# A change to a kernel

A Trainium2 kernel in raw Bass. Each change is traced through the code before it is run; then its result is given, and at the end why.

## The inputs

From the reference program:

~~~python
D_MODEL = 1024
BATCH = 1
SEQ = 256
DEPTH = 2
DEC_BATCH = 8
DEC_SEQ = 8
PAST_LEN = 256
PAGE_SIZE = 128
N_RET_LAYERS = DEPTH // 2
N_MOBA_LAYERS = DEPTH - N_RET_LAYERS
RET_HEADS = 4
RET_DK = D_MODEL // RET_HEADS
RET_DV = 2 * RET_DK
RET_VW = RET_HEADS * RET_DV
RET_CHUNK = 128
ROPE_BASE = 10000.0
MOBA_HEADS = 8
MOBA_HD = D_MODEL // MOBA_HEADS
MOBA_W = MOBA_HEADS * MOBA_HD
MOBA_BLOCK = 256
MOBA_TOPK = 3
MOBA_Q_BLOCK = 64
REL_BUCKETS = 32
REL_MAX_DIST = 128
EPS = 1e-6
kernel_name = "yoco_retention_moba_step"
_drawn_inputs = setup_inputs
def setup_inputs(seed: int = 0) -> dict:
    key = jax.random.key(seed)
    ks = jax.random.split(key, 20)
    n_pages = PAST_LEN // PAGE_SIZE
    n_used = DEC_BATCH * n_pages
    n_phys = n_used + n_used // 4
    def nrm(k, shape, scale):
        return jax.random.normal(k, shape, jnp.float32) * scale
    def gain(k, shape):
        return 1.0 + 0.02 * jax.random.normal(k, shape, jnp.float32)
    ret_in_w = 2 * RET_HEADS * RET_DK + 2 * RET_VW
    return {
        "x_prompt": nrm(ks[0], (BATCH, SEQ, D_MODEL), 1.0),
        "x_sample": nrm(ks[1], (DEC_BATCH, DEC_SEQ, D_MODEL), 1.0),
        "state_ret": nrm(ks[2], (N_RET_LAYERS, DEC_BATCH, RET_HEADS, RET_DK, RET_DV), RET_DK ** -0.5),
        "cache_k": nrm(ks[3], (n_phys, PAGE_SIZE, MOBA_HEADS, MOBA_HD), 1.0),
        "cache_v": nrm(ks[4], (n_phys, PAGE_SIZE, MOBA_HEADS, MOBA_HD), 1.0),
        "page_table": jax.random.permutation(ks[5], n_phys)[:n_used].reshape(DEC_BATCH, n_pages).astype(jnp.int32),
        "ret_norm_w": gain(ks[6], (N_RET_LAYERS, D_MODEL)),
        "ret_w_in": nrm(ks[7], (N_RET_LAYERS, D_MODEL, ret_in_w), D_MODEL ** -0.5),
        "ret_gn_w": gain(ks[8], (N_RET_LAYERS, RET_HEADS, RET_DV)),
        "ret_w_out": nrm(ks[9], (N_RET_LAYERS, RET_VW, D_MODEL), RET_VW ** -0.5),
        "kv_norm_w": gain(ks[10], (D_MODEL,)),
        "w_kv": nrm(ks[11], (D_MODEL, 2 * MOBA_W), D_MODEL ** -0.5),
        "k_norm_w": gain(ks[12], (MOBA_HD,)),
        "moba_norm_w": gain(ks[13], (N_MOBA_LAYERS, D_MODEL)),
        "moba_w_in": nrm(ks[14], (N_MOBA_LAYERS, D_MODEL, 2 * MOBA_W), D_MODEL ** -0.5),
        "q_norm_w": gain(ks[15], (N_MOBA_LAYERS, MOBA_HD)),
        "moba_w_out": nrm(ks[16], (N_MOBA_LAYERS, MOBA_W, D_MODEL), MOBA_W ** -0.5),
        "rel_bias": nrm(ks[17], (REL_BUCKETS, MOBA_HEADS), 0.5),
    }
def setup_inputs(seed=0):
    import zlib
    import numpy as np
    out = dict(_drawn_inputs(seed))
    spreads = {}
    factors = {'ret_gn_w': 5.472,
     'kv_norm_w': 2.907,
     'k_norm_w': 3.073,
     'moba_norm_w': 8.0,
     'q_norm_w': 8.0}
    for name, (base, spread) in spreads.items():
        noise = np.random.default_rng([zlib.crc32(name.encode()), seed]).standard_normal(out[name].shape)
        drawn = base * np.exp(spread * noise) if base else spread * noise
        out[name] = __import__('jax').numpy.asarray(drawn.astype(out[name].dtype))
    for name, factor in factors.items():
        out[name] = (out[name] * factor).astype(out[name].dtype)
    return out
~~~

## The kernel

This version passes the check below. Parts that the changes do not touch are left out, as marked.

~~~python
import math
from contextlib import ExitStack
import numpy as np
import concourse.bass as bass
from concourse import mybir
F32 = mybir.dt.float32
F32R = mybir.dt.float32r
I32 = mybir.dt.int32
ALU = mybir.AluOpType
ACT = mybir.ActivationFunctionType
AX = mybir.AxisListType
P = 128
D = 1024
KT = D // P
TP, TS = 256, 64
T = TP + TS
NSEQ, NEW = 8, 8
RH, DK, DV = 4, 256, 512
MH, HD = 8, 128
PAST, PAGE = 256, 128
NPG = PAST // PAGE
EPS = 1e-6
MASKED = -1e30
BUCKETS, MAX_DIST = 32, 128
CW = 2048
RAW = 3
NST = 8
NCP = 4
FAR = PAST + NEW - 1
LINE = 392
TOK = [(0, P), (P, P), (TP, TS)]
FIRST_K = (2, 3, 0, 1, 4, 5, 6, 7)
PAIRED = ("rv", "mk", "mv", "mo")
TILES = {"rq": 2, "rk": 2, "rv": 3, "rg": 2, "ro": 2, "mq": 2, "mk": 3, "mv": 3, "mg": 2, "mo": 3}
LOG_DECAY = [math.log1p(-(2.0 ** (-5 - h))) for h in range(RH)]
C_COS, C_SIN = 0, T
C_DS = 2 * T
C_QD = C_DS + RH * TS
C_KDP = C_QD + RH * TS
C_KDS = C_KDP + 2 * RH
C_SB = C_KDS + RH
C_DT = C_SB
C_N = C_DT + RH * TP
def shape_constants():
    half = DK // 2
    inv = np.float32(10000.0) ** (-np.arange(half, dtype=np.float32) / half)
    pos = np.concatenate([np.arange(TP), PAST + np.tile(np.arange(NEW), NSEQ)]).astype(np.float32)
# ... lines 48 to 56 left out
    same = (t[:, None] // NEW == t[None, :] // NEW) & (t[None, :] >= t[:, None])
# ... lines 58 to 74 left out
def kp_banks(n):
    return (6, 7) if n % 2 else (3, 4)
def sb_bank(pair):
    return (6, 3, 5, 5)[pair]
def xr_bank(n):
    return (3, 3, 3, 4, 3, 4)[n]
def tile_order(kind, a, b):
    return (2, 0, 1) if (kind, a, b) == ("mo", 1, 1) else tuple(range(TILES[kind]))
def make_schedule():
    chunks, steps, use, used = [], [], {}, [0] * 8
    def fill(bank, *key):
        use[(*key, bank)] = used[bank]
        used[bank] += 1
    tiles, tile_bank = [0], {}
    def chunk(kind, a, b, gaps):
# ... lines 90 to 119 left out
        steps.append(("ENDCHUNK", c))
    banks = {"RP": (3,), "KT": (3, 4), "SC": (5,), "OP": (6, 7), "SF": (3, 4), "FX": (5,), "XC": (), "UP": (6, 7, 3, 4), "SS": (5,), "SR": (), "SG": (), "SM": (),
             "GNA": (), "US": (), "SH": (), "BT": (6,), "NORM": (7,), "QS": (), "QSS": (7,), "QR": (), "KP": (), "KS": (),
             "KX": (6, 7), "SN": (4,), "MB": (), "SE": (), "SA": (), "SD": (), "SB": (), "PV": (), "YC": (), "YT": (5,), "PG": (), "YA": (), "YB": (),
             "A": (3,), "B": (4,), "C": (6,), "W": (), "SQ": (), "NS": (), "RMS": (), "ME": (), "NB": (),
             "ST": (), "PN": (), "QT": (7,), "XR": ()}
    def add(*s):
        for b in banks[s[0]]:
            fill(b, *s)
        if s[0] == "XC" and s[2] == 0:
            fill(5, "UR", s[1])
        if s[0] == "KS" and s[1] % 4 == 0:
            fill(5, "PS", s[1] // 4)
        if s[0] == "KP":
            for b in kp_banks(s[1]):
                fill(b, *s)
        if s[0] == "SB":
            fill(sb_bank(s[1]), *s)
        if s[0] == "XR":
            fill(xr_bank(s[1]), *s)
        if s == ("PV", 0):
            fill(7, "OSM")
        if s == ("NS", 5):
            fill(5, "NORM", 1)
        if s == ("QS", 0):
            fill(5, "QSS")
        steps.append(s)
    def states(h):
        return [[], [("XC", h, 0), ("UP", h, 0)], [("UP", h, 1)], [("XC", h, 1), ("UP", h, 2)], [("UP", h, 3)], [],
                [("FX", h), ("GNA", h), ("SG", h)], [("US", h)], [("SS", h)], [("SR", h), ("SM", h)]]
    for kt in range(KT):
        fill(kt, "X", kt)
    steps.append(("X",))
    steps.append(("NORM", 0))
    for h in range(RH):
        u = states(h - 1) if h else [[]] * 10
        chunk("rq", h, 0, u[0:2] if h else [[("ST", 0)], []])
        chunk("rk", h, 0, u[2:4] if h else [([("RP",)], [("BT",)]), []])
        chunk("rv", h, 0, u[4:7])
        chunk("rv", h, 1, u[7:10])
        chunk("rg", h, 0, [[("KT", h)], [("SC", h)] + ([("SH", h - 1)] if h in (1, 2) else [])])
        chunk("rg", h, 1, [[("OP", h)], [("SF", h)]])
    def halves(g):
        return [(g[2 * n], g[2 * n + 1]) for n in range(len(g) // 2)]
    g = [[] for _ in range(32)]
    for at, step in ((0, ("XC", 3, 0)), (1, ("SH", 2)), (2, ("XC", 3, 1)), (4, ("FX", 3)), (4, ("GNA", 3)), (5, ("SG", 3)),
                     (6, ("SS", 3)), (8, ("SR", 3)), (9, ("SM", 3)), (11, ("SH", 3)), (13, ("UP", 3, 0)), (16, ("UP", 3, 1)),
                     (19, ("UP", 3, 2)), (22, ("UP", 3, 3)), (24, ("US", 3))):
        g[at].append(step)
    for n in range(KT - 1):
        g[18 + 2 * n] += [("SQ", n), ("W", n)]
        if n == 5:
            g[20 + 2 * n].append(("NS", n))
    g[31].append(("NS", KT - 2))
    g[29].append(("MB",))
    g = halves(g)
    for n in range(8):
        chunk("ro", n // 4, n % 4, g[2 * n:2 * n + 2])
    add("W", KT - 1)
    add("SQ", KT - 1)
    mid = [[("NS", KT - 1)]] + [[("ME", n)] + ([("QS", 0)] if n == 5 else []) for n in range(MH - 1)]
    end = [[("RMS",)]] + [[] for _ in range(MH - 1)]
    for kt in range(KT + 1):
        end[1 + (kt + 1) // 2].append(("NB", kt))
    end[6].append(("ST", 1))
    g = [(mid[n], end[n]) for n in range(MH)]
    for c in range(4):
# ... lines 187 to 192 left out
        at = 2 + 3 * n
# ... lines 194 to 210 left out
    for n, at in enumerate((6, 6, 9, 9, 12, 12, 15, 15, 21, 21, 24, 24, 27, 27, 30, 30)):
# ... lines 212 to 224 left out
    for n, at in enumerate((27, 28, 30, 30, 31, 31)):
# ... lines 226 to 236 left out
def build(nc, a):
# ... lines 238 to 240 left out
    with ctx:
        def sb(name, shape, dt=F32, stack=ctx):
            return stack.enter_context(nc.sbuf_tensor(name, shape, dt))
        def sem(name):
            return ctx.enter_context(nc.semaphore(name))
# ... lines 246 to 264 left out
        W_RET, W_KV, W_MOBA, W_GN, W_Q = 0, 8, 16, 24, 40
        ret = ExitStack()
        def rb(name, shape, dt=F32):
            return sb(name, shape, dt, ret)
        st = rb("st", [P, NST, 2 * DV])
        cst = rb("cst", [P, C_SB])
        dt = rb("dt", [P, TP])
        rin = rb("rin", [P, T])
        raw_qk = rb("raw_qk", [P, 2, 2, T])
        qT = rb("qT", [P, 2, T])
        keys = ExitStack()
        kT = sb("kT", [P, 2, T], F32, keys)
        keys.close()
        kT_split = rb("kT_split", [P, 2 * T], F32R)
        qz = rb("qz", [P, 2 * NSEQ * 32 + 16])
        cross = scr.ap().rearrange("p k t -> p (k t)")[:, 4 * T:4 * T + DV]
        values = ExitStack()
        vp = sb("vp", [P, 2, DV], F32, values)
        values.close()
        vp_lo = rb("vp_lo", [P, 2, DV], F32R)
        vp_hi = scr_split[:, 4 * T:4 * T + 2 * DV].rearrange("p (t e) -> p t e", t=2)
        vs = rb("vs", [TS, DV])
        vs_split = rb("vs_split", [P, DV], F32R)
        vs_hi, vs_lo = vs_split[0:TS, :], vs_split[TS:P, :]
        vq = rb("vq", [P, NSEQ // 2, DV], F32R)
        decayed = ExitStack()
        kd = sb("kd", [P, 2, DK], F32, decayed)
        decayed.close()
        kd_lo = rb("kd_lo", [P, 2, DK], F32R)
        kd_hi = kT_split[:, 0:2 * DK].rearrange("p (t k) -> p t k", t=2)
        ks = rb("ks", [TS, DK])
        ks_hi = rb("ks_hi", [TS, DK], F32R)
        ks_lo = rb("ks_lo", [TS, DK], F32R)
        kq = rb("kq", [P, NSEQ // 2, P], F32R)
        gs = rb("gs", [P, 4, T])
        diag = gs.ap().rearrange("p e t -> p (e t)")[:, 0:3 * P].rearrange("p (t i) -> p t i", t=3)
        scores = ExitStack()
        sT = sb("sT", [P, TP], F32, scores)
        scores.close()
        sT_lo = rb("sT_lo", [P, TP], F32R)
        sT_hi = rb("sT_hi", [P, TP], F32R)
        sT_own = rb("sT_own", [P, P])
        s2 = rb("s2", [TS, P])
        s2_hi = rb("s2_hi", [P, P], F32R)
        s2_lo = rb("s2_lo", [TS, P], F32R)
        s2_at = s2.ap().rearrange("p (j x) -> p j x", j=4)
        fin = rb("fin", [P, 2, DV])
        spare = fin.ap().rearrange("p d e -> p (d e)")
        wrow = spare[0:41, 0:P]
        rt = spare[:, 0:2 * T].rearrange("p (n t) -> p n t", n=2)
        hot = spare[0:BUCKETS, 2 * T:2 * T + FAR + 1]
        relb = spare[0:BUCKETS, 2 * T + FAR + 1:2 * T + FAR + 1 + MH]
        line = gs.ap().rearrange("p e t -> p (e t)")[0:MH, 3 * P:3 * P + LINE]
        ret.close()
        moba = ExitStack()
        def mb(name, shape, dt=F32):
            return sb(name, shape, dt, moba)
        cache = mb("cache", [P, NCP, D])
        mkT = mb("mkT", [P, MH, T])
        mqT = mb("mqT", [P, MH, T])
        mvp = mb("mvp", [P, 2, D])
        mvs = mb("mvs", [P, D])
        rows = mb("rows", [P, 3, 512])
        ktc = mb("ktc", [P, 2, MH, P])
        tb = mb("tb", [P, MH, TP])
        bs = mb("bs", [P, 2, PAST + NEW])
# ... lines 331 to 353 left out
        bank = [ctx.enter_context(nc.psum_tensor(f"bank{i}", [P, 512], F32)) for i in range(8)]
        v_rows = nc.dram_tensor("v_rows", (NSEQ, 4, NEW, DV), F32, kind="Internal").ap()
        k_rows = nc.dram_tensor("k_rows", (NSEQ, 4, NEW, DK), F32, kind="Internal").ap()
        one_line = nc.dram_tensor("bias_line", (MH, LINE), F32, kind="Internal").ap()
        scratch = nc.dram_tensor("bias_lines", (P, MH, LINE), F32, kind="Internal").ap()
        x_loaded = [sem(f"x_loaded{t}") for t in range(3)]
        eye_loaded, wrow_loaded, cst_loaded = sem("eye_loaded"), sem("wrow_loaded"), sem("cst_loaded")
        roots_done, diag_done, wcols_done = sem("roots_done"), sem("diag_done"), sem("wcols_done")
        first_w_loaded, second_w_loaded, silu_done = sem("first_w_loaded"), sem("second_w_loaded"), sem("silu_done")
        w_loaded = [sem(f"w_loaded{i}") for i in range(RAW)]
        w_hi_done, w_lo_done, first_lo_done = sem("w_hi_done"), sem("w_lo_done"), sem("first_lo_done")
        bank_full = [sem(f"bank_full{i}") for i in range(8)]
        bank_read = [sem(f"bank_read{i}") for i in range(8)]
        eps_done = sem("eps_done")
        vp_hi_done, vp_lo_done, kd_hi_done, kd_lo_done = sem("vp_hi_done"), sem("vp_lo_done"), sem("kd_hi_done"), sem("kd_lo_done")
        sq_done, sq_sum_done, pair_sum_done = sem("sq_done"), sem("sq_sum_done"), sem("pair_sum_done")
        unsplit_done = sem("unsplit_done")
        x_hi_done, x_lo_done = sem("x_hi_done"), sem("x_lo_done")
        x_rest = [sem(f"x_rest{t}") for t in range(1, 3)]
        wrow_turned, ones_loaded, ret_w_loaded = sem("wrow_turned"), sem("ones_loaded"), sem("ret_w_loaded")
        squares_done, sums_done = sem("squares_done"), sem("sums_done")
        rot_done = sem("rot_done")
        sT_done, sT_hi_done, sT_lo_done = sem("sT_done"), sem("sT_hi_done"), sem("sT_lo_done")
        vs_hi_done, vs_lo_done = sem("vs_hi_done"), sem("vs_lo_done")
        s2_hi_done, s2_lo_done = sem("s2_hi_done"), sem("s2_lo_done")
        ks_hi_done, ks_lo_done = sem("ks_hi_done"), sem("ks_lo_done")
        v_rows_stored, k_rows_stored = sem("v_rows_stored"), sem("k_rows_stored")
        vq_loaded, kq_loaded = sem("vq_loaded"), sem("kq_loaded")
        dt_loaded = sem("dt_loaded")
        qz_done = sem("qz_done")
        gated_done = sem("gated_done")
        y_done, y_hi_done, y_lo_done = sem("y_done"), sem("y_hi_done"), sem("y_lo_done")
        fin_stored = sem("fin_stored")
        st_loaded = [sem(f"st_loaded{i}") for i in range(NST)]
        st_stored = [sem(f"st_stored{i}") for i in range(NST)]
        act_steps, dve_steps, pool_steps = sem("act_steps"), sem("dve_steps"), sem("pool_steps")
        table_loaded, knw_loaded, pages_loaded = sem("table_loaded"), sem("knw_loaded"), sem("pages_loaded")
        line_stored, lines_stored = sem("line_stored"), sem("lines_stored")
        bias_loaded, tb_loaded, bn_done = sem("bias_loaded"), sem("tb_loaded"), sem("bn_done")
        wide_cleared, pads_cleared = sem("wide_cleared"), sem("pads_cleared")
        q_sq_done = sem("q_sq_done")
        cache_loaded = [sem(f"cache_loaded{i}") for i in range(NCP)]
        ks_done = sem("ks_done")
        pv_done = sem("pv_done")
        key_sq_done, key_sum_done, kss_done = sem("key_sq_done"), sem("key_sum_done"), sem("kss_done")
        rows_stored, pair_half = sem("rows_stored"), sem("pair_half")
# ... lines 400 to 407 left out
            def __init__(self, eng, s):
                self.eng, self.s, self.n = eng, s, 0
            def __call__(self, ins):
                ins.then_inc(self.s, 1)
                self.n += 1
            def wait(self):
                self.eng.wait_ge(self.s, self.n)
        def await_free(pe, b, *key):
            if use[(*key, b)]:
                pe.wait_ge(bank_read[b], use[(*key, b)])
        def await_full(eng, b, *key):
            eng.wait_ge(bank_full[b], use[(*key, b)] + 1)
        def await_read(eng, b, *key):
            eng.wait_ge(bank_read[b], use[(*key, b)] + 1)
        def await_lo(eng, c, n):
            if c == 0 and n == 3:
                eng.wait_ge(first_lo_done, 1)
            else:
                eng.wait_ge(w_lo_done, 4 * c + n if c else (2, 1, 3)[n])
        def await_ks(eng, n):
            b = n // 2
            if n < 0:
                return
            if b % 4 == 3:
                await_full(eng, 5, "PS", b // 4)
            else:
                eng.wait_ge(ks_done, b + 1 - (b + 1) // 4)
        def window(n, bb):
            return wide[:, n, 24 * bb:24 * bb + 32]
        def x_pieces(c):
            return KT // 2 if chunks[c][0] in PAIRED else KT
        hi_parts = [s for s in steps if s[0] in ("YA", "PG")]
        lo_parts = [s for s in steps if s[0] in ("YB", "PG")]
        def y_hi(*step):
            return 3 * KT + hi_parts.index(step) + 1
        def y_lo(*step):
            return 3 * KT + lo_parts.index(step) + 1
        def await_ret_over(eng):
            for s in range(RH * NSEQ - NST, RH * NSEQ):
                eng.wait_ge(st_stored[s % NST], 16 * (s // NST + 1))
            eng.wait_ge(fin_stored, 16 * RH)
            eng.wait_ge(y_lo_done, RH)
        def qz_at(d):
            flat = qz[:, 256 * d:256 * d + 272].rearrange("p (g x) -> p g x", x=136)
            return flat[:, :, 0:P].rearrange("p g (j m) -> p g j m", m=32)[:, :, :, 0:NEW]
        def y_now(h):
            return raw_qk.ap().rearrange("p a e t -> p (a e) t") if h == 2 else scr[:, 0:4, :]
        def y_parts(h):
            k0 = 4 * (h % 2)
            hi, lo = (ym_hi, ym_lo) if h < 2 else (xn_hi, xn_lo)
            return hi[:, k0:k0 + 4, 0:T], lo[:, k0:k0 + 4, :]
        def residual(n):
            return cache[0:TOK[n // 2][1], n // 2, 512 * (n % 2):512 * (n % 2) + 512]
        def up_bank(b, d):
            return (6, 7, 3, 4)[2 * (b % 2) + d]
        def tile_use(kind, i):
            c = [k for k, x in enumerate(chunks) if x[0] == kind and (kind not in PAIRED or x[2])][i // TILES[kind]]
            return next((s[3], *s[:3]) for s in steps if s[:3] == ("TILE", c, i % TILES[kind]))
        def await_chunk_used(eng, c):
            if chunks[c][0] in PAIRED and chunks[c][2] == 0:
                eng.wait_ge(pair_half, sum(x[0] in PAIRED and x[2] == 0 for x in chunks[0:c + 1]))
            else:
                await_full(eng, *next((s[3], *s[:3]) for s in steps if s[:3] == ("TILE", c, TILES[chunks[c][0]] - 1)))
# ... lines 471 to 484 left out
        def chunk_view(buf, c, s):
            return buf[:, s, :].rearrange("p (k n) -> p k n", k=x_pieces(c))
# ... lines 487 to 489 left out
        def out_rows(name):
            p, s = a[f"{name}_prompt"], a[f"{name}_sample"]
            if name != "y":
                p, s = p.rearrange("b t h d -> b t (h d)"), s.rearrange("b t h d -> b t (h d)")
            return [p[0, 0:P], p[0, P:TP], s.rearrange("b t d -> (b t) d")]
# ... lines 495 to 497 left out
        def _(sp):
            n_stored = [0]
            skew = MH * LINE - 1
            def store(dst, src):
                sp.dma_start(dst, src).then_inc(stored, 16)
                n_stored[0] += 16
            def load_chunk(c):
                if c >= nchunks:
                    return
                if c >= RAW:
                    await_lo(sp, c - RAW, 2)
                    await_lo(sp, c - RAW, 3)
                to, src = chunk_view(w_raw, c, c % RAW), chunk_source(c)
                sp.dma_start(to, src).then_inc(w_loaded[c % RAW], 16)
            def load_state(s):
                if s >= RH * NSEQ:
                    return
                if s >= NST:
                    sp.wait_ge(st_stored[s % NST], 16 * (s // NST))
                elif s < 3:
                    await_full(sp, KT - 1, "X", KT - 1)
                    sp.wait_ge(roots_done, 2)
                sp.dma_start(st[:, s % NST, :].rearrange("p (k e) -> p k e", k=2),
                             st_dram[s % NSEQ, s // NSEQ]).then_inc(st_loaded[s % NST], 16)
            def store_state(s):
                for d in range(2):
                    await_read(sp, up_bank(s, d), "UP", s // NSEQ, s % NSEQ // 2)
                sp.dma_start(st_out[s % NSEQ, s // NSEQ],
                             st[:, s % NST, :].rearrange("p (k e) -> p k e", k=2)).then_inc(st_stored[s % NST], 16)
            def load_pair(pair):
                load_state(2 * pair)
                load_state(2 * pair + 1)
            def store_pair(pair):
                store_state(2 * pair)
                store_state(2 * pair + 1)
            def load_page(n):
                m, vals = n % 16, n >= 16
                if n >= 16 + NCP:
                    sp.wait_ge(pv_done, n - 15 - NCP)
                elif n >= NCP:
                    await_full(sp, kp_banks(n - NCP)[1], "KP", n - NCP)
                page = sp.value_load(pages[0:1, m:m + 1], min_val=0, max_val=a["cache_k"].shape[0] - 1)
                src = a["cache_v"] if vals else a["cache_k"]
                sp.dma_start(cache[:, n % NCP, :], src[bass.ds(page, 1)].rearrange("o p h d -> p (o h d)"))\
                    .then_inc(cache_loaded[n % NCP], 16)
# ... lines 543 to 559 left out
            for step in steps:
# ... lines 561 to 579 left out
                elif kind == "KT":
                    h = step[1]
                    sp.wait_ge(vs_lo_done, h + 1)
                    if h:
                        sp.wait_ge(vq_loaded, 64 * h)
# ... lines 585 to 588 left out
                elif kind == "SC":
# ... lines 590 to 596 left out
                    if h:
                        await_full(sp, up_bank(1, 1), "UP", h - 1, 3)
                    for q in range(4):
                        sp.dma_start(vq[32 * q:32 * q + 32, :, :].bitcast(F32),
# ... lines 601 to 672 left out
        def _(pe):
            def close(mm, b):
                mm.then_inc(bank_full[b], 1)
            def turn_x(t, c0, m, blocks):
                for kt in blocks:
                    if t == 1 and kt == 3:
                        pe.wait_ge(wcols_done, 1)
                    mm = pe.transpose(bank[kt][:, c0:c0 + m], st[0:m, t, P * kt:P * kt + P], ident[0:m, 0:m])
                    if t == 2:
                        close(mm, kt)
# ... lines 683 to 750 left out
            for step in steps:
                kind = step[0]
                if kind == "X":
                    pe.wait_ge(eps_done, 1)
                    for n in range(5):
                        pe.matmul(bank[7][:, 0:TP], qz[:, 0:P], qz[:, 0:TP], start=True, stop=True)
                    pe.wait_ge(eye_loaded, 16)
                    for t, (c0, m) in enumerate(TOK):
# ... lines 759 to 763 left out
                    for n in range(3):
                        pe.matmul(bank[7][:, 384:512], qz[:, 0:P], qz[:, 0:P], start=True, stop=True)
                elif kind == "RP":
                    pe.wait_ge(diag_done, 1)
                    pe.wait_ge(ones_loaded, 16)
                    await_free(pe, 3, *step)
                    for t, (c0, m) in enumerate(TOK):
                        pe.matmul(bank[3][:, c0:c0 + m], ones[0:m, :], diag[0:m, t, 0:m], start=True, stop=True)
                    pe.wait_ge(wrow_loaded, 16 * 4)
                    close(pe.transpose(bank[3][:, 384:425], wrow[:, :], ident[0:41, 0:41]), 3)
# ... lines 774 to 804 left out
                elif kind == "OP":
# ... lines 806 to 813 left out
                    for e in range(4):
# ... lines 815 to 818 left out
                        at = slice(P * e, P * e + P)
                        pe.matmul(o, vp_hi[:, 0, at], sT_hi[:, :], start=True, stop=False)
                        pe.matmul(o, vp_hi[:, 0, at], sT_lo[:, :], start=False, stop=False)
                        pe.matmul(o, vp_lo[:, 0, at], sT_hi[:, :], start=False, stop=False)
                        mm = pe.matmul(o[:, P:TP], vp[:, 1, at], sT_own[:, :], start=False, stop=True)
                        if e % 2:
                            close(mm, b)
                elif kind == "SF":
                    h = step[1]
                    pe.wait_ge(vp_hi_done, h + 1)
                    pe.wait_ge(kd_lo_done, h + 1)
                    pe.wait_ge(vp_lo_done, 2 * h + 2)
                    for d in range(2):
                        await_free(pe, 3 + d, *step)
                        at = slice(P * d, P * d + P)
                        for t in range(2):
                            pe.matmul(bank[3 + d][:, :], kd_hi[:, t, at], vp_hi[:, t, :], start=t == 0, stop=False)
                            pe.matmul(bank[3 + d][:, :], kd_hi[:, t, at], vp_lo[:, t, :], start=False, stop=False)
                            mm = pe.matmul(bank[3 + d][:, :], kd_lo[:, t, at], vp_hi[:, t, :], start=False, stop=t == 1)
                        close(mm, 3 + d)
                elif kind == "XC":
                    h, g = step[1:]
                    if g == 0:
                        pe.wait_ge(qz_done, h + 1)
                        await_free(pe, 5, "UR", h)
                    for b in range(4 * g, 4 * g + 4):
                        pe.wait_ge(st_loaded[b], 16 * (h + 1))
                    for d in range(2):
                        for j in range(4):
                            b = 4 * g + j
                            q0 = 256 * d + 32 * b
                            mm = pe.matmul(bank[5][32 * j:32 * j + 32, :], qz[:, q0:q0 + 32], st[:, b, DV * d:DV * d + DV],
                                           start=g == 0 and d == 0, stop=g == 1 and d == 1)
                    if g == 0:
                        pe.wait_ge(vs_lo_done, h + 1)
                        pe.wait_ge(s2_hi_done, 2 * h + 2)
                        pe.matmul(bank[5][:, :], s2_hi[:, :], vs_split[:, :], start=False, stop=False, skip_group_check=True)
                        pe.wait_ge(s2_lo_done, h + 1)
                        pe.matmul(bank[5][:, :], s2_lo[:, :], vs_hi, start=False, stop=False, skip_group_check=True)
                    else:
                        close(mm, 5)
                elif kind == "UP":
                    h, pair = step[1:]
                    if pair == 0:
                        pe.wait_ge(vq_loaded, 64 * (h + 1))
                        pe.wait_ge(kq_loaded, 64 * (h + 1))
                    for q in range(4):
                        await_free(pe, up_bank(q // 2, q % 2), *step)
                    for q in range(4):
                        rows_at = slice(32 * q, 32 * q + 32)
                        b = up_bank(q // 2, q % 2)
                        close(pe.matmul(bank[b][:, :], kq[rows_at, pair, :], vq[rows_at, pair, :], start=True, stop=True), b)
                elif kind == "FX":
                    await_free(pe, 5, *step)
                    for e in range(4):
                        mm = pe.transpose(bank[5][:, P * e:P * e + P], cross[:, P * e:P * e + P], ident)
                    close(mm, 5)
                elif kind == "SS":
                    pe.wait_ge(sq_sum_done, step[1] + 1)
                    await_free(pe, 5, *step)
                    close(pe.matmul(bank[5][:, 0:T], ones, scr[:, 4, :], start=True, stop=True), 5)
                elif kind == "BT":
                    pe.wait_ge(table_loaded, 32)
                    await_free(pe, 6, *step)
                    close(pe.matmul(bank[6][0:MH, 0:FAR + 1], relb[:, :], hot[:, :], start=True, stop=True), 6)
                elif kind == "QS":
                    g = step[1]
# ... lines 886 to 892 left out
                    if g:
                        for pair in range(4):
                            mm = pe.matmul(bank[5][:, TP + pair:TP + pair + 1], flat_sqs[:, P * pair:P * pair + P], ones[:, 0:1],
                                           start=True, stop=True)
                        close(mm, 5)
                elif kind == "QT":
# ... lines 899 to 913 left out
                elif kind == "KS":
# ... lines 915 to 920 left out
                    for half_at in range(2):
                        for j in range(4):
                            h = 4 * half_at + j
                            mm = pe.matmul(bank[5][32 * j:32 * j + 32, PAST * half_at:PAST * half_at + PAST],
                                           window(2 * h + b // 4, b % 4), ktc[:, :, h, :],
                                           start=b % 4 == 0 and half_at == 0, stop=b % 4 == 3 and half_at == 1,
                                           skip_group_check=True)
                    if b % 4 == 3:
                        close(mm, 5)
# ... lines 930 to 935 left out
                    def key_columns(i, t):
                        c0, m = TOK[t]
                        at = 256 * (c % 2) + P * i
                        return pe.transpose(bank[6 + i][:, c0:c0 + m], rows[0:m, t, at:at + P], ident[0:m, 0:m])
# ... lines 940 to 945 left out
                elif kind == "SN":
# ... lines 947 to 949 left out
                    for u in range(4):
                        for j in range(4):
                            h, c0 = 4 * (u % 2) + j, TP + 32 * (u // 2)
                            mm = pe.matmul(bank[4][32 * j:32 * j + 32, TS * u:TS * u + TS], mqT[:, h, c0:c0 + 32], mkT[:, h, TP:T],
                                           start=True, stop=True)
                    close(mm, 4)
                elif kind == "SB":
# ... lines 957 to 963 left out
                elif kind == "PV":
# ... lines 965 to 971 left out
                    for half_at in range(2):
                        u = 2 * (b // 4) + half_at
                        for j in range(4):
                            h = 4 * half_at + j
                            mm = pe.matmul(bank[7][32 * j:32 * j + 32, P * u:P * u + P], window(8 * half_at + 4 * pg + j, b % 4),
                                           cache[:, (16 + m) % NCP, P * h:P * h + P], start=m == 0 and half_at == 0, stop=False,
                                           skip_group_check=True)
                    mm.then_inc(pv_done, 1)
                elif kind == "PN":
# ... lines 981 to 983 left out
                    for u in range(4):
                        for j in range(4):
                            h = 4 * (u % 2) + j
                            mm = pe.matmul(bank[7][32 * j:32 * j + 32, P * u:P * u + P], ptn[:, u, 32 * j:32 * j + 32],
                                           mvs[:, P * h:P * h + P], start=False, stop=u == 3, skip_group_check=True)
                    close(mm, 7)
                elif kind == "YT":
# ... lines 991 to 1002 left out
                elif kind == "A":
# ... lines 1004 to 1007 left out
                    await_free(pe, 3, *step)
                    pe.matmul(bank[3][:, 0:TP], mqT[:, h, P:TP], mkT[:, h, 0:TP], start=True, stop=True)
                    close(pe.matmul(bank[3][:, TP:TP + P], mqT[:, h, 0:P], mkT[:, h, 0:P], start=True, stop=True), 3)
                elif kind == "B":
                    h = step[1]
# ... lines 1013 to 1017 left out
                elif kind == "C":
                    h = step[1]
                    await_read(pe, 4, "B", h)
                    await_free(pe, 6, *step)
                    pe.matmul(bank[6][:, 0:TP], mvp[:, 0, P * h:P * h + P], pt[:, h % 2, 0:TP], start=True, stop=False)
                    close(pe.matmul(bank[6][:, P:TP], mvp[:, 1, P * h:P * h + P], pt[:, h % 2, TP:TP + P],
                                    start=False, stop=True), 6)
        @block.scalar
        def _(act):
            done = Steps(act, act_steps)
            def lower_half(dst, b):
                act.activation(dst, bank[b][TS:P, :], ACT.Copy).then_inc(half_done, 1)
            def split_hi(c, n):
                if c >= nchunks:
                    return
                if c == 0 and n < 2:
                    act.wait_ge((second_w_loaded, first_w_loaded)[n], 16)
                elif n == (2 if c == 0 else 0):
                    act.wait_ge(w_loaded[c % RAW], 16 * (c // RAW + 1))
                    if c >= 2:
                        await_chunk_used(act, c - 2)
                part = slice(CW // 4 * n, CW // 4 * (n + 1))
                act.activation(w_hi[:, c % 2, part], w_raw[:, c % RAW, part], ACT.Copy).then_inc(w_hi_done, 1)
            for r0, name, n in ((W_RET, "ret_norm_w", 8), (W_KV, "kv_norm_w", 8), (W_MOBA, "moba_norm_w", 8),
# ... lines 1042 to 1045 left out
                act.dma_start(wrow[r0:r0 + n, :], v.rearrange("(r p) -> r p", p=P)).then_inc(wrow_loaded if r0 else ret_w_loaded, 16)
            act.wait_ge(eps_done, 1)
            nk = 0
            for step in steps:
                kind = step[0]
                if kind == "WS":
                    split_hi(*step[1:])
                elif kind == "XC" and step[2] == 1:
                    await_full(act, 5, "UR", step[1])
                    act.activation(cross[:, :], bank[5][:, :], ACT.Copy).then_inc(bank_read[5], 1)
# ... lines 1056 to 1122 left out
                    def scaled(kt):
                        if kt < 2:
                            await_read(act, kt, "X", kt)
                        else:
                            await_full(act, kt, "X", kt)
                        src = xT[:, kt, :] if kt < 2 else bank[kt][:, 0:T]
                        act.activation(xn_hi[:, kt, 0:T], src, ACT.Copy,
                                       scale=wcols[:, W_RET + kt:W_RET + kt + 1]).then_inc(x_hi_done, 1)
                    def keep(kt):
                        act.wait_ge(x_lo_done, kt + 1)
                        act.activation(xT[:, kt, :], bank[kt][:, 0:T], ACT.Copy).then_inc(bank_read[kt], 1)
# ... lines 1134 to 1154 left out
                elif kind == "TILE":
# ... lines 1156 to 1188 left out
                    elif what == "rv":
                        if h:
                            await_full(act, 5, "UR", h - 1)
                            act.wait_ge(vs_lo_done, h)
                        lower_half(vs[:, :], b)
                        if h:
                            act.wait_ge(v_rows_stored, 64 * h)
                        await_read(act, b, *step[:3])
                        act.activation(vs_hi, vs[:, :], ACT.Copy, scale=rms[0:TS, 2:3]).then_inc(vs_hi_done, 1)
                    elif what == "mk":
                        m = TOK[i][1]
# ... lines 1200 to 1236 left out
                elif kind == "SC":
# ... lines 1238 to 1248 left out
                    for at in (0, TS):
                        act.activation(s2_hi[at:at + TS, :], s2[:, :], ACT.Copy).then_inc(s2_hi_done, 1)
                elif kind == "OP":
                    h = step[1]
# ... lines 1253 to 1269 left out
                elif kind == "GNA":
                    h = step[1]
                    await_read(act, 5, "FX", h)
                    act.activation(scr[:, 4:8, :], scr[:, 0:4, :], ACT.Square).then_inc(sq_done, 1)
                elif kind == "SS":
# ... lines 1275 to 1361 left out
        def _(dve):
            done = Steps(dve, dve_steps)
            def split_lo(c, n):
                if c >= nchunks:
                    return
                part = slice(CW // 4 * n, CW // 4 * (n + 1))
                dve.wait_ge(w_hi_done, 4 * c + n + 1 if c else (2, 1, 3, 4)[n])
                dve.tensor_tensor(w_lo[:, c % 2, part], w_raw[:, c % RAW, part], w_hi[:, c % 2, part].bitcast(F32),
                                  ALU.subtract).then_inc(w_lo_done, 1)
            def normed(kt, col, src):
                dve.scalar_tensor_tensor(scr[:, kt, :], src, wcols[:, col + kt:col + kt + 1], rsb[:, :],
                                         ALU.mult, ALU.mult).then_inc(unsplit_done, 1)
            def lower(kt):
                dve.wait_ge(x_hi_done, kt + 1)
                dve.tensor_tensor(xn_lo[:, kt, :], scr[:, kt, :], xn_hi[:, kt, 0:T].bitcast(F32), ALU.subtract)\
                    .then_inc(x_lo_done, 1)
            n_half = [0]
            def upper_half(dst, b):
                n_half[0] += 1
                dve.wait_ge(half_done, n_half[0])
                return dve.tensor_tensor(dst, bank[b][0:TS, :], dst, ALU.add)
            def values_lo(h, t):
                dve.wait_ge(vp_hi_done, h + 1)
                dve.tensor_tensor(vp_lo[:, t, :], vp[:, t, :], vp_hi[:, t, :].bitcast(F32), ALU.subtract).then_inc(vp_lo_done, 1)
            def own_values_lo(h):
                dve.wait_ge(vs_hi_done, h + 1)
                dve.scalar_tensor_tensor(vs_lo, vs[:, :], rms[0:TS, 2:3], vs_hi.bitcast(F32), ALU.mult, ALU.subtract)\
                    .then_inc(vs_lo_done, 1)
            nk = 0
            for step in steps:
# ... lines 1392 to 1394 left out
                elif kind == "NORM":
                    def scaled_lo(kt):
                        dve.wait_ge(x_hi_done, FIRST_K.index(kt) + 1)
                        src = xT[:, kt, :] if kt < 2 else bank[kt][:, 0:T]
                        dve.scalar_tensor_tensor(xn_lo[:, kt, :], src, wcols[:, W_RET + kt:W_RET + kt + 1],
                                                 xn_hi[:, kt, 0:T].bitcast(F32), ALU.mult, ALU.subtract).then_inc(x_lo_done, 1)
                    for kt in range(2):
                        await_full(dve, kt, "X", kt)
# ... lines 1403 to 1439 left out
                elif kind == "W":
                    kt = step[1]
                    dve.wait_ge(x_hi_done, KT + kt + 1)
                    dve.scalar_tensor_tensor(ym_lo[:, kt, :], xT[:, kt, :], wcols[:, W_MOBA + kt:W_MOBA + kt + 1],
                                             ym_hi[:, kt, :].bitcast(F32), ALU.mult, ALU.subtract).then_inc(x_lo_done, 1)
                elif kind == "RMS":
                    await_read(dve, 5, "NORM", 1)
                    done(dve.reciprocal(rsb[:, :], rsb[:, :]))
                    done.wait()
                elif kind == "NB":
# ... lines 1450 to 1452 left out
                    if kt:
                        dve.wait_ge(x_hi_done, 2 * KT + kt)
                        dve.tensor_tensor(xn_lo[:, kt - 1, :], scr[:, kt - 1, :], xn_hi[:, kt - 1, 0:T].bitcast(F32),
                                          ALU.subtract).then_inc(x_lo_done, 1)
                elif kind == "ME":
                    head = step[1]
# ... lines 1459 to 1533 left out
                elif kind == "SC":
# ... lines 1535 to 1540 left out
                        await_full(dve, 5, "UR", h - 1)
                    dve.wait_ge(dt_loaded, 16 * (h + 1))
                    dve.tensor_tensor(sT[:, :], bank[5][:, 0:TP], dt[:, :], ALU.mult).then_inc(sT_done, 1)
                    dve.tensor_tensor(sT_own[:, :], bank[5][:, TP:TP + P], dt[:, 0:P], ALU.mult)
                    if h == 0:
                        dve.wait_ge(eps_done, 1)
                    for g in range(2):
                        at = TS // 2 * g
                        decay = cst[0:TS, C_DS + TS * h + at:C_DS + TS * h + at + TS // 2]
                        raw = bank[5][0:TS, TP + P + at:TP + P + at + TS // 2]
                        ins = dve.tensor_tensor(s2_at[:, :, NEW * g:NEW * g + NEW], raw.rearrange("p (j t) -> p j t", j=4),
                                                decay.rearrange("p (j t) -> p j t", j=4), ALU.mult)
                    ins.then_inc(bank_read[5], 1)
                    dve.wait_ge(sT_hi_done, h + 1)
                    dve.tensor_tensor(sT_lo[:, :], sT[:, :], sT_hi[:, :].bitcast(F32), ALU.subtract).then_inc(sT_lo_done, 1)
                    values_lo(h, 0)
                elif kind == "OP":
                    h = step[1]
                    dve.wait_ge(kd_hi_done, h + 1)
                    dve.tensor_tensor(kd_lo[:, :, :], kd[:, :, :], kd_hi.bitcast(F32), ALU.subtract).then_inc(kd_lo_done, 1)
                    dve.wait_ge(s2_hi_done, 2 * h + 2)
                    dve.tensor_tensor(s2_lo[:, :], s2[:, :], s2_hi[0:TS, :].bitcast(F32), ALU.subtract).then_inc(s2_lo_done, 1)
                    await_full(dve, 7, *step)
                    values_lo(h, 1)
                elif kind == "UP":
                    h, pair = step[1:]
                    for q in range(4):
                        b, d = 2 * pair + q // 2, q % 2
                        await_full(dve, up_bank(b, d), *step)
                        state = st[:, b, DV * d:DV * d + DV]
                        dve.scalar_tensor_tensor(state, state, math.exp(NEW * LOG_DECAY[h]), bank[up_bank(b, d)][:, :],
                                                 ALU.mult, ALU.add).then_inc(bank_read[up_bank(b, d)], 1)
                elif kind == "FX":
                    await_full(dve, 5, *step)
                    for g in range(2):
                        new = scr[:, 0:4, TP + TS // 2 * g:TP + TS // 2 * g + TS // 2].rearrange("p e (j t) -> p e j t", j=4)
                        out = bank[5][:, :].rearrange("p (e j x) -> p e j x", e=4, j=4)
                        ins = dve.tensor_copy(new, out[:, :, :, NEW * g:NEW * g + NEW])
                    ins.then_inc(bank_read[5], 1)
                elif kind == "SR":
                    await_read(dve, 5, "SS", step[1])
                    done(dve.reciprocal(rsb[:, :], rsb[:, :]))
                    done.wait()
                elif kind == "GNA":
                    dve.wait_ge(sq_done, step[1] + 1)
                    done(dve.tensor_tensor(scr[:, 4:6, :], scr[:, 4:6, :], scr[:, 6:8, :], ALU.add))
                    done.wait()
                    dve.tensor_tensor(scr[:, 4, :], scr[:, 4, :], scr[:, 5, :], ALU.add).then_inc(sq_sum_done, 1)
                elif kind == "SG":
                    h = step[1]
                    dve.wait_ge(silu_done, 2 * h + 2)
# ... lines 1592 to 1596 left out
                elif kind == "SM":
# ... lines 1598 to 1603 left out
                    if step[1] < RH - 1:
                        await_read(dve, *tile_use("rv", 3 * step[1] + 5))
                        own_values_lo(step[1] + 1)
                elif kind == "SH":
                    h = step[1]
                    dve.wait_ge(y_hi_done, h + 1)
                    hi, lo = y_parts(h)
                    dve.tensor_tensor(lo, y_now(h), hi.bitcast(F32), ALU.subtract)\
                        .then_inc(y_lo_done, 1)
                elif kind == "MB":
# ... lines 1614 to 1644 left out
                elif kind == "SA":
# ... lines 1646 to 1664 left out
                    else:
                        done(ins)
                        done.wait()
                    dve.tensor_reduce(nmxs[:, p:p + 1], ps[:, p % 2, :], AX.X, ALU.max, negate=True).then_inc(sa_max, 1)
                elif kind == "SD":
                    p = step[1]
# ... lines 1671 to 1674 left out
                elif kind == "A":
# ... lines 1676 to 1685 left out
                    await_read(dve, 3, *step)
                    dve.tensor_reduce(nmx[:, h % 2, 0:1], pp[:, h % 2, 0:TP], AX.X, ALU.max, negate=True)
                    dve.tensor_reduce(nmx[:, h % 2, 1:2], pp[:, h % 2, TP:TP + P], AX.X, ALU.max, negate=True).then_inc(a_max, 1)
                    dve.wait_ge(a_exp, h + 1)
                    done(dve.reciprocal(den[:, h % 2, :], den[:, h % 2, :]))
# ... lines 1691 to 1703 left out
                elif kind == "YB":
                    h = step[1]
                    dve.wait_ge(x_hi_done, y_hi("YA", h))
                    dve.tensor_tensor(xn_lo[:, h, 0:TP], yf[:, h % 2, :], xn_hi[:, h, 0:TP].bitcast(F32), ALU.subtract)\
                        .then_inc(x_lo_done, 1)
                elif kind == "PG":
                    hs = slice(4 * step[1], 4 * step[1] + 4)
                    await_full(dve, 5, "YT")
                    dve.wait_ge(gate_done, 4 * step[1] + 4)
                    for n in range(2):
                        at = slice(32 * n, 32 * n + 32)
                        ins = dve.scalar_tensor_tensor(yfs[:, hs, at], bank[5][:, TP * n:TP * n + TP].rearrange("p (h m) -> p h m", h=MH)[:, hs, :],
                                                       0.5, scr[:, hs, TP:T][:, :, at], ALU.mult, ALU.mult)
                    ins.then_inc(yfs_done, 1)
                    dve.wait_ge(x_hi_done, y_hi(*step))
                    dve.tensor_tensor(xn_lo[:, hs, TP:T], yfs[:, hs, :], xn_hi[:, hs, TP:T].bitcast(F32), ALU.subtract)\
                        .then_inc(x_lo_done, 1)
        @block.gpsimd
        def _(pool):
            done = Steps(pool, pool_steps)
            done(pool.memset(eps[:, 0:1], EPS))
            done(pool.memset(qz[:, :], 0.0))
            done(pool.memset(s2[:, :], 0.0))
            done.wait()
            pool.memset(eps[:, 1:2], EPS * HD).then_inc(eps_done, 1)
            cos, sin = cst[:, C_COS:C_COS + T], cst[:, C_SIN:C_SIN + T]
            part = slice(3 * CW // 4, CW)
            pool.wait_ge(w_hi_done, 4)
            pool.tensor_tensor(w_lo[:, 0, part], w_raw[:, 0, part], w_hi[:, 0, part].bitcast(F32), ALU.subtract)\
                .then_inc(first_lo_done, 1)
            for step in steps:
                kind = step[0]
                if kind == "TILE" and chunks[step[1]][0] in ("rq", "rk") and step[2] == 1:
                    c, i, b = step[1:]
                    what, h, _ = chunks[c]
                    qk = int(what == "rk")
                    if h == 0 and qk == 0:
                        pool.wait_ge(cst_loaded, 16)
                    for n in range(2):
                        await_read(pool, *tile_use(what, 2 * h + n))
                    if h:
                        await_full(pool, 4, "SF", h - 1)
                    x1, x2, dst = raw_qk[:, qk, 0, :], raw_qk[:, qk, 1, :], (qT, kT)[qk]
                    if done.n > 1:
                        done.wait()
                    if h:
                        pool.wait_ge(fin_stored, 16 * h)
# ... lines 1751 to 1754 left out
                    done.wait()
                    done(pool.tensor_tensor(dst[:, 0, :], rt[:, 0, :], rt[:, 1, :], ALU.subtract))
                    ins = pool.tensor_tensor(dst[:, 1, :], x1, x2, ALU.add)
                    ins.then_inc(rot_done, 1)
                    pool.wait_ge(rot_done, 2 * h + qk + 1)
                elif kind == "KT":
                    pool.wait_ge(ks_hi_done, step[1] + 1)
                    pool.tensor_tensor(ks_lo[:, :], ks[:, :], ks_hi[:, :].bitcast(F32), ALU.subtract).then_inc(ks_lo_done, 1)
                    if step[1]:
                        await_full(pool, 5, "UR", step[1] - 1)
# ... lines 1765 to 1798 left out
_OUTS = [("y_prompt", (1, TP, D)), ("y_sample", (NSEQ, NEW, D)),
# ... lines 1800 to 1802 left out
def kernel(**inputs):
    import concourse.bacc as bacc
    from concourse.bass_utils import run_bass_kernel_spmd
    nc = bacc.Bacc("TRN2", target_bir_lowering=False, num_devices=1)
    arrays, aps = {}, {}
    given = {name: np.ascontiguousarray(v) for name, v in inputs.items()}
    given["c_ret"], given["c_eye"], given["c_hot"] = shape_constants()
    for name, v in given.items():
        arrays[f"in_{name}"] = v
        aps[name] = nc.dram_tensor(f"in_{name}", v.shape, mybir.dt.from_np(v.dtype), kind="ExternalInput").ap()
    for name, shape in _OUTS:
        aps[name] = nc.dram_tensor(f"out_{name}", shape, F32, kind="ExternalOutput").ap()
# ... lines 1815 to 1818 left out
~~~

## The check

Each version is built for the chip and then run in the instruction-level simulator with its race detector on. The run must end, and the outputs must be finite and agree with the reference within bounds. A version can fail by a data race, a semaphore race, a deadlock, NaN or inf, wrong values, a read of memory that it has not written, or a refusal by the build. The simulator fills memory that was never written with NaN and refuses most reads of bytes that still belong to an earlier tile.

## Change 1, to the kernel above

~~~diff
--- before.py
+++ after.py
@@ -145,7 +145,7 @@
             fill(5, "QSS")
         steps.append(s)
     def states(h):
-        return [[], [("XC", h, 0), ("UP", h, 0)], [("UP", h, 1)], [("XC", h, 1), ("UP", h, 2)], [("UP", h, 3)], [],
+        return [[], [("XC", h, 0), ("XC", h, 1), ("UP", h, 0)], [("UP", h, 1)], [("UP", h, 2)], [("UP", h, 3)], [],
                 [("FX", h), ("GNA", h), ("SG", h)], [("US", h)], [("SS", h)], [("SR", h), ("SM", h)]]
     for kt in range(KT):
         fill(kt, "X", kt)
@@ -162,7 +162,7 @@
     def halves(g):
         return [(g[2 * n], g[2 * n + 1]) for n in range(len(g) // 2)]
     g = [[] for _ in range(32)]
-    for at, step in ((0, ("XC", 3, 0)), (1, ("SH", 2)), (2, ("XC", 3, 1)), (4, ("FX", 3)), (4, ("GNA", 3)), (5, ("SG", 3)),
+    for at, step in ((0, ("XC", 3, 0)), (0, ("XC", 3, 1)), (1, ("SH", 2)), (4, ("FX", 3)), (4, ("GNA", 3)), (5, ("SG", 3)),
                      (6, ("SS", 3)), (8, ("SR", 3)), (9, ("SM", 3)), (11, ("SH", 3)), (13, ("UP", 3, 0)), (16, ("UP", 3, 1)),
                      (19, ("UP", 3, 2)), (22, ("UP", 3, 3)), (24, ("US", 3))):
         g[at].append(step)
@@ -306,7 +306,7 @@
         sT_own = rb("sT_own", [P, P])
         s2 = rb("s2", [TS, P])
         s2_hi = rb("s2_hi", [P, P], F32R)
-        s2_lo = rb("s2_lo", [TS, P], F32R)
+        s2_lo = rb("s2_lo", [P, P], F32R)
         s2_at = s2.ap().rearrange("p (j x) -> p j x", j=4)
         fin = rb("fin", [P, 2, DV])
         spare = fin.ap().rearrange("p d e -> p (d e)")
@@ -375,7 +375,7 @@
         rot_done = sem("rot_done")
         sT_done, sT_hi_done, sT_lo_done = sem("sT_done"), sem("sT_hi_done"), sem("sT_lo_done")
         vs_hi_done, vs_lo_done = sem("vs_hi_done"), sem("vs_lo_done")
-        s2_hi_done, s2_lo_done = sem("s2_hi_done"), sem("s2_lo_done")
+        s2_hi_done, s2_lo_done, s2_lo_cleared = sem("s2_hi_done"), sem("s2_lo_done"), sem("s2_lo_cleared")
         ks_hi_done, ks_lo_done = sem("ks_hi_done"), sem("ks_lo_done")
         v_rows_stored, k_rows_stored = sem("v_rows_stored"), sem("k_rows_stored")
         vq_loaded, kq_loaded = sem("vq_loaded"), sem("kq_loaded")
@@ -841,6 +841,11 @@
                     if g == 0:
                         pe.wait_ge(qz_done, h + 1)
                         await_free(pe, 5, "UR", h)
+                        pe.wait_ge(vs_lo_done, h + 1)
+                        pe.wait_ge(s2_lo_cleared, 1)
+                        pe.wait_ge(s2_lo_done, h + 1)
+                        pe.matmul(bank[5][:, :], s2_hi[:, :], vs_split[:, :], start=True, stop=False, skip_group_check=True)
+                        pe.matmul(bank[5][:, :], s2_lo[:, :], vs_split[:, :], start=False, stop=False, skip_group_check=True)
                     for b in range(4 * g, 4 * g + 4):
                         pe.wait_ge(st_loaded[b], 16 * (h + 1))
                     for d in range(2):
@@ -848,14 +853,8 @@
                             b = 4 * g + j
                             q0 = 256 * d + 32 * b
                             mm = pe.matmul(bank[5][32 * j:32 * j + 32, :], qz[:, q0:q0 + 32], st[:, b, DV * d:DV * d + DV],
-                                           start=g == 0 and d == 0, stop=g == 1 and d == 1)
-                    if g == 0:
-                        pe.wait_ge(vs_lo_done, h + 1)
-                        pe.wait_ge(s2_hi_done, 2 * h + 2)
-                        pe.matmul(bank[5][:, :], s2_hi[:, :], vs_split[:, :], start=False, stop=False, skip_group_check=True)
-                        pe.wait_ge(s2_lo_done, h + 1)
-                        pe.matmul(bank[5][:, :], s2_lo[:, :], vs_hi, start=False, stop=False, skip_group_check=True)
-                    else:
+                                           start=False, stop=g == 1 and d == 1, skip_group_check=True)
+                    if g:
                         close(mm, 5)
                 elif kind == "UP":
                     h, pair = step[1:]
@@ -1559,7 +1558,7 @@
                     dve.wait_ge(kd_hi_done, h + 1)
                     dve.tensor_tensor(kd_lo[:, :, :], kd[:, :, :], kd_hi.bitcast(F32), ALU.subtract).then_inc(kd_lo_done, 1)
                     dve.wait_ge(s2_hi_done, 2 * h + 2)
-                    dve.tensor_tensor(s2_lo[:, :], s2[:, :], s2_hi[0:TS, :].bitcast(F32), ALU.subtract).then_inc(s2_lo_done, 1)
+                    dve.tensor_tensor(s2_lo[0:TS, :], s2[:, :], s2_hi[0:TS, :].bitcast(F32), ALU.subtract).then_inc(s2_lo_done, 1)
                     await_full(dve, 7, *step)
                     values_lo(h, 1)
                 elif kind == "UP":
@@ -1726,6 +1725,9 @@
             done(pool.memset(s2[:, :], 0.0))
             done.wait()
             pool.memset(eps[:, 1:2], EPS * HD).then_inc(eps_done, 1)
+            pool.wait_ge(eps_done, 1)
+            pool.memset(s2_lo[TS:P, :].bitcast(F32), 0.0).then_inc(s2_lo_cleared, 1)
+            pool.wait_ge(s2_lo_cleared, 1)
             cos, sin = cst[:, C_COS:C_COS + T], cst[:, C_SIN:C_SIN + T]
             part = slice(3 * CW // 4, CW)
             pool.wait_ge(w_hi_done, 4)
~~~

### Trace

1. The diff, hunk by hunk.
 - `states(h)`: ("XC",h,1) moves from beside ("UP",h,2) to directly after ("XC",h,0).
 - The table for head 3: ("XC",3,1) moves from slot 2 to slot 0, ahead of ("SH",2).
 - `s2_lo`: shape [64,128] becomes [128,128], F32R.
 - A new semaphore, `s2_lo_cleared`.
 - PE, XC g=0: the `s2_hi` and `s2_lo` matmuls come first, `start=True` on the `s2_hi` one, and `s2_lo` now pairs with all of `vs_split`. The waits `vs_lo_done`, `s2_lo_cleared` and `s2_lo_done` precede them.
 - PE: the state matmuls lose their start, gain `skip_group_check`, and the old block with its `s2_hi_done` wait goes.
 - DVE, OP: writes `s2_lo[0:TS, :]`.
 - Pool: a memset of `s2_lo[TS:P, :]` through an F32 view, with waits around it.

2. Bank 5 bookkeeping. `add` fills (5,"UR",h) when `s[2] == 0`, so its number is taken at XC 0, whose place is unchanged. Does another bank 5 use fall between UR and its reader? Before the change the group stayed open across ("UP",h,0) and ("UP",h,1) for heads 0 to 2, which use banks 6, 7, 3 and 4, and across ("SH",2) for head 3; now XC 1 follows at once. PE closes bank 5 once, under `if g:`, and Act increments `bank_read[5]` once at `step[2] == 1`. FX and SS come later in both lists. The counts are unchanged for heads 0, 1, 2 and 3.

3. Accumulation bits. The `s2_hi` matmul has M=128 and N=512 with `start=True`: by the Trainium skill's PSUM page, that clears the bits of the whole bank over all four quadrants and overwrites. The `s2_lo` matmul then adds. State matmuls: g=0, d=0, j=0 writes partitions 0-31 with start=False, so it adds to set bits; j=3 writes 96-127; g=1, d=1 carries `stop=True` in each quadrant. Formerly each quadrant was started at g=0, d=0, once per j. Is any start left over that would wipe the sum? `start=False` now stands on all 16 state matmuls, so none. Every matmul has K=128, so no two row tiles meet, and all are issued by PE in order.

4. The product. `s2_hi` holds s2's high part in rows 0-63 and again in 64-127; `vs_split` holds high then low. The first matmul gives hi·hi + hi·lo. The second gives lo·hi + (rows 64-127 of `s2_lo`)·vs_lo. Those rows are zero by the memset, and vs_lo is finite once written, so the extra term is 0. The total equals the old one apart from addition order.

5. Who writes `s2_lo` rows before the first read? Rows 0-63: DVE at OP(h), `then_inc(s2_lo_done, 1)`, and PE waits h+1. Rows 64-127: Pool, once, and PE waits `s2_lo_cleared` 1. DVE never touches the upper half afterwards, so the zeros hold for all four heads. Only one increment of `s2_lo_cleared` exists, so its waits have one meaning.

6. The removed `s2_hi_done` wait of 2h+2. Does PE still see both Act copies? DVE waits `s2_hi_done, 2 * h + 2` before the subtraction whose completion raises `s2_lo_done`; PE waits that. For h=0 this is 2 then 1; for h=3, 8 then 4. Order holds through DVE. Likewise `vs_lo_done` h+1 follows `vs_hi_done` h+1 in `own_values_lo`, covering the high half of `vs_split`.

7. Overwrites of these operands. DVE at SC(h) waits UR h-1 before its later `s2_lo` write at OP(h). Act at "rv" waits UR h-1 before rewriting vs. UR closes on the last state matmul, after the s2 matmuls in program order, and the tensor engine page has matmuls complete in order. The guard covers the moved reads. Act's own `s2_hi` rewrite has its guard partly in lines left out, but it reads s2, which DVE rewrites only after UR h-1.

8. Act's copy into `cross` now runs earlier. `cross` begins at 4T of scr, the same offset as `vp_hi` in `scr_split`, whose definition is left out; assume they share bytes. Could the copy overwrite `vp_hi` while SF(h) reads it? The copy waits UR full; SF(h) lies in the chunk before XC(h) on PE, so its matmuls are complete by then. DVE's read of `vp_hi` in `values_lo` is ordered too, since SF waits `vp_lo_done` 2h+2. Squares of head h-1 in `scr[:, 4:8, :]` are consumed by SS(h-1), well before. FX still reads `cross` after UR's read count through `await_free`.

9. Does earlier XC 1 deadlock? PE now needs states 4-7 before UP 0. With NST=8, a load for head h+1 slot b needs `st_stored`, which follows UP(h, b//2) of the earlier head; nothing in `load_state` needs UP of the same head. The SP steps that issue the loads are partly left out, so the issue point cannot be quoted. With eight slots for eight sequences, a load for head h is unblocked by head h-1's stores, whose last UP and US steps lie in the earlier part of head h's chunks, before XC(h). For head 0 no store is needed. The printed lines show no cycle.

10. Act waits for UR at its new place. PE's needs there: `qz_done`, bank 5 free (`bank_read[5]`), `vs_lo_done`, `s2_lo_cleared`, `s2_lo_done` and loads. OP(h) and SM(h-1) both precede XC(h) in `steps`, so Act owes nothing later. For head 3, Act does the copy before SH(2); PE's XC(3,1) waits on nothing SH(2) makes. No cycle.

11. Pool's memset. It is on partitions 64-127, in SBUF, start 64, legal. The wait on `eps_done` 1 is met by the preceding Pool instruction. Pool then goes on to `w_hi_done` 4, on which the memset has no bearing. The F32R tile is written through `.bitcast(F32)`: zero needs no rounding, and `vq` is likewise filled through an F32 view by DMA. Whether the builder demands a rounded producer when an engine writes it is the remaining question; the Trainium skill does not say.

12. Space and later owners. The tile's per-partition size stays 512 bytes, so addresses do not move. The moba tensors that reuse the bytes are gated by `await_ret_over`, which needs the final stores after UP(3), themselves after XC(3) on PE; the memset precedes XC(0). DVE's `s2_lo[0:TS, :]` matches the shapes of `s2` and `s2_hi[0:TS, :]`.

13. Weighing. No fault was found in banks, sums, ordering or counts. Remaining doubts are the unseen issue point of the state loads and a builder objection to the F32 view of the memset. The riskiest new access is PE's read of `s2_lo` rows 64-127, closed by `pe.wait_ge(s2_lo_cleared, 1)`. The forecast is that the version passes.

Verdict before the run: it passes the check (chance of passing: 84 in 100).

### Result

The version passed the check. It also gave the right result on a Trainium2 chip.

## Why change 1 passed

A near version failed with a data race:

~~~text
RaceCondition: Serialization hazard (Pool instruction with Q7 core 4 writing SBUF partitions 64-79 then Pool instruction with Q7 core 0 writing SBUF partitions 64-79): the earlier instruction is Pool instruction #6 and engine Pool is only synchronized with Pool instructions through #4 when the current instruction issues; two Q7 cores both reading, or both writing, the same 16 SBUF partitions at the same time can corrupt data and hang the Pool engine (seen on trn2 hardware). Make the Pool engine wait for the earlier instruction's completion before it issues the current one.
Earlier instruction:
[cut]
~~~

From that version to this one:

~~~diff
--- before.py
+++ after.py
@@ -376,5 +376,5 @@
         sT_done, sT_hi_done, sT_lo_done = sem("sT_done"), sem("sT_hi_done"), sem("sT_lo_done")
         vs_hi_done, vs_lo_done = sem("vs_hi_done"), sem("vs_lo_done")
-        s2_hi_done, s2_lo_done = sem("s2_hi_done"), sem("s2_lo_done")
+        s2_hi_done, s2_lo_done, s2_lo_cleared = sem("s2_hi_done"), sem("s2_lo_done"), sem("s2_lo_cleared")
         ks_hi_done, ks_lo_done = sem("ks_hi_done"), sem("ks_lo_done")
         v_rows_stored, k_rows_stored = sem("v_rows_stored"), sem("k_rows_stored")
@@ -843,4 +843,5 @@
                         await_free(pe, 5, "UR", h)
                         pe.wait_ge(vs_lo_done, h + 1)
+                        pe.wait_ge(s2_lo_cleared, 1)
                         pe.wait_ge(s2_lo_done, h + 1)
                         pe.matmul(bank[5][:, :], s2_hi[:, :], vs_split[:, :], start=True, stop=False, skip_group_check=True)
@@ -1723,7 +1724,9 @@
             done(pool.memset(qz[:, :], 0.0))
             done(pool.memset(s2[:, :], 0.0))
-            done(pool.memset(s2_lo[TS:P, :].bitcast(F32), 0.0))
             done.wait()
             pool.memset(eps[:, 1:2], EPS * HD).then_inc(eps_done, 1)
+            pool.wait_ge(eps_done, 1)
+            pool.memset(s2_lo[TS:P, :].bitcast(F32), 0.0).then_inc(s2_lo_cleared, 1)
+            pool.wait_ge(s2_lo_cleared, 1)
             cos, sin = cst[:, C_COS:C_COS + T], cst[:, C_SIN:C_SIN + T]
             part = slice(3 * CW // 4, CW)
~~~

The riskiest place is Pool's new memset of `s2_lo[TS:P, :]`. Its operand starts at partition 64, so Q7 core 0 writes partitions 64-79. The neighbouring memset of `qz` starts at 0 on 128 partitions, so core 4 writes 64-79 there; the memsets of `eps`, whose shape is left out, presumably do the same. Rule, from the message: two Q7 cores writing the same 16 partitions must be separated by a wait for the earlier instruction's completion. The GPSIMD page adds that consecutive Pool instructions are no barrier.

In the passing version `done.wait()` completes the first three memsets and `pool.wait_ge(eps_done, 1)` the fourth before core 0 starts. Afterwards `pool.wait_ge(s2_lo_cleared, 1)` keeps the `w_lo` subtraction, whose core 4 covers 64-79 again, behind the clear; `w_hi_done` 4 would not order it.

The near version put the clear straight after the `qz` and `s2` memsets, with `done.wait()` only behind it. The message reports core 4, then core 0, both writing 64-79, with Pool synchronized only through #4 while the earlier instruction is #6. That earlier one is likely the `qz` or the `eps` memset; the printed part does not name it. The different bytes in the buffers do not matter to this rule.

PE's sum also holds: the single `start=True` matmul covers all four quadrants, and the 16 state matmuls only add.

The trace in hindsight. The outcome was right, but the deciding risk was not examined. Steps 3, 5 and 6 soundly close the accumulation, the zero rows and the dropped `s2_hi_done` wait.

Step 11's "Pool then goes on to `w_hi_done` 4" leaves out `pool.wait_ge(s2_lo_cleared, 1)`, which comes first. It saw the `eps_done` wait is met, without seeing that it separates core 4 from core 0 on partitions 64-79. Step 13 names PE's wait on `s2_lo_cleared` as the closing line; the Pool waits around the memset close the greater risk.

Steps 7 to 9 rest partly on left-out lines: Act's guard, `scr_split`, the state-load issue points. The pass settles the two doubts of step 13, the load order and the F32 view of the memset.

To carry over. When a Pool instruction is added whose operand starts at another partition than its neighbours', count its Q7 cores from that start and check for a completion wait both before and after it, even where the buffers differ.
